# Hybrid transformer layer: attention, pooled mixing, gating and a convolutional feed-forward

A Trainium2 kernel in Tile, and a series of changes to it. Each change is traced through the code, then its result is given.

Engine calls are first recorded as operations in a `Plan`, which schedules them, chooses tile slots and then emits them in the chosen order, with read and write dependences on tiles enforced by semaphores. Most matmul operands are split into a high and a low `F32R` part and multiplied as three products that accumulate in PSUM, with tags `mm`, `tr`, `av` and `sc` sharing the banks. The main stream normalises and projects the input, runs attention and mixes the heads through `wno`, while stream `f` computes the pooling branch and gates and parks results in the DRAM tiles `tdr` and `gdr`. Larger products run in pairs through `seven`, which prepares seven combined weight operands per pair and prefetches part of the next pair's weights, in the order of `SEQ`, into `ahead`. The output projection and then the down projection, which follows the up projection and its convolution, accumulate into `x2`, which `put` stores to `out`.

## The inputs

The reference program's inputs, by name, type and shape:

~~~text
x: float32 [1, 512, 1024]
positions: int32 [1, 512]
mix_norm_g: float32 [1, 1024]
w_in: float32 [1, 1024, 3864]
q_norm_g: float32 [1, 64]
k_norm_g: float32 [1, 3, 64]
cmp_pe: float32 [1, 2, 32, 64]
cmp_w1: float32 [1, 2, 32, 64, 128]
cmp_w2: float32 [1, 2, 128, 64]
pool_w: float32 [1, 4, 128, 128]
pool_scale: float32 [1, 512]
w_pool_out: float32 [1, 512, 1024]
w_nsa_out: float32 [1, 512, 1024]
w_out: float32 [1, 1024, 1024]
ffn_norm_g: float32 [1, 1024]
w_up: float32 [1, 1024, 5632]
conv_w: float32 [1, 3, 2816]
conv_b: float32 [1, 2816]
w_down: float32 [1, 2816, 1024]
~~~

## The kernel

This version passes the check below. Parts that the changes do not touch are left out, as marked.

~~~python
import math
from contextlib import ExitStack, contextmanager
import concourse.bass as bass
import concourse.tile as tile
from concourse import mybir
from concourse._compat import with_exitstack
F32 = mybir.dt.float32
F32R = mybir.dt.float32r
I32 = mybir.dt.int32
AF = mybir.ActivationFunctionType
ALU = mybir.AluOpType
AX = mybir.AxisListType.X
P = 128
T = 512
NT = 4
D = 1024
KD = 8
H = 8
DH = 64
NB = 31
FF = 2816
KF = 22
EPS = 1e-6
BIG = 1e30
INV = [1.0, 0.1939227432012558, 0.03760603070259094, 0.007292664609849453,
       0.0014142135623842478, 0.00027424818836152554, 5.3182957344688475e-05,
       1.0313385246263351e-05]
MAGIC = 12582912.0
# ... lines 29 to 31 left out
PAR = {}
# ... lines 33 to 37 left out
NPAR = _o
CST = {}
_o = 0
for _n, _w in (("ident", 128), ("cmask", 128), ("valid", 4), ("recip", 64), ("inv", 8), ("mask", 512)):
    CST[_n] = (_o, _o + _w)
    _o += _w
NCST = CST["mask"][0]
PAGES = 56
RINGS = {"wraw": 3, "whi": 3, "wlo": 3}
PLAIN = 3
LATE = ((0, 1), (4, 5), (2, 3))
LATEG = ((6, 7),)
WPLAIN = 1
DIRECT = (0, 1, 3)
GROUPS = (0, 4, 8, 12, 16)
AT = (5, 9, 13, 17)
MID = (0, 1, 2, 3)
TRIES = 12
FILL = (128,)
MIXED = 8
STAGE = 110.0
RESERVE = 3
BASE = 5.0
LEAD = 0.1
SWITCH = 0.02
RATE = 331000.0
LANDS = (1.0, 1.0, 1.5, 1.5, 2.0, 2.0)
EXTRA = 0.7
TRIALS = ((0.6, RATE, 0.0), (1.0, RATE, 1.5), (1.6, RATE, 0.5), (1.0, 0.9 * RATE, 1.0))
AHEAD = 2
def _span(x):
    ap = [list(v) for v in x.ap]
    row = ap[0][0] or 1
    p0, f0 = divmod(x.offset, row) if ap[0][1] > 1 else (0, x.offset)
    lo = hi = f0
    for st, n in ap[1:]:
        if st < 0:
            lo += st * (n - 1)
        else:
            hi += st * (n - 1)
    return p0, p0 + ap[0][1], lo, hi + 1
def _cols(x):
    n = 1
    for _, c in list(x.ap)[1:]:
        n *= c
    return n
# ... lines 84 to 86 left out
    def __init__(self, i, eng, stream):
        self.i, self.eng, self.stream = i, eng, stream
        self.calls, self.cost, self.tail, self.land = [], 0.0, 0.0, 0
        self.deps, self.succ, self.allocs, self.tiles = set(), [], [], set()
        self.due, self.port = 0.0, False
class Engine:
    def __init__(self, plan, name):
        self.plan, self.name = plan, name
    def __getattr__(self, method):
        def call(*a, **kw):
            self.plan.note(self.name, method, a, kw)
        return call
class Plan:
    OUT = ("out", "accum_out", "ap")
    FIFO = ("wraw", "whi", "wlo")
    def __init__(self, nc, found):
        self.found, self.made, self.slot = found, [], {}
        self.real = {"PE": nc.tensor, "ACT": nc.scalar, "DVE": nc.vector, "POOL": nc.gpsimd, "SP": nc.sync}
        self.engines = [Engine(self, n) for n in ("PE", "ACT", "DVE", "POOL", "SP")]
        self.ops, self.tag, self.writes, self.reads, self.users = [], {}, {}, {}, {}
        self.caps, self.rank, self.count, self.psum, self.early = {}, {}, {}, set(), {}
        self.fine = set()
        self.stream, self.open, self.after = "m", None, []
        self.span, self.lead, self.base = [0, 0], LEAD, BASE
        self.pinned = []
    def tile(self, pool, shape, dt, name, tag, bufs, psum=False):
        if self.found:
            if tag not in self.caps:
                for i in range(bufs):
                    pool.tile(self.found[2][tag, i], dt, name=tag, tag="%s.%d" % (tag, i), bufs=1)
            at = self.found[1][len(self.made)]
            t = pool.tile(list(shape), dt, name=name, tag="%s.%d" % (tag, at), bufs=1)
        else:
            t = pool.tile(list(shape), dt, name=name, tag=tag, bufs=bufs)
        n = t.tensor.name
        self.made.append((n, list(shape)))
        self.tag[n] = tag
        self.caps[tag] = bufs
        self.users[n] = []
        self.rank[n] = self.count.get(tag, 0)
        self.count[tag] = self.rank[n] + 1
        if psum:
            self.psum.add(n)
        return t
    @contextmanager
    def on(self, stream):
        old, self.stream = self.stream, stream
        yield
        self.stream = old
    @contextmanager
    def unit(self):
        self.open = "new"
        yield
        self.open = None
    @contextmanager
    def behind(self, *ops):
        old, self.after = self.after, list(ops)
        yield
        self.after = old
    def last(self):
        return self.ops[-1]
    def note(self, eng, method, a, kw):
        if self.open is None or self.open == "new":
            op = Op(len(self.ops), eng, self.stream)
# ... lines 151 to 187 left out
    def price(self, eng, method, outs, ins, a, kw):
        n = max(_cols(x) for x in outs + ins)
        if method == "dma_start":
            x = outs[0]
            size = x.ap[0][1] * _cols(x) * 4 if hasattr(x, "ap") else 0
            return (0.87 if eng == "POOL" else 0.45), 0.0, size * (1.75 if kw.get("accum_op") is not None else 1.0)
        if eng == "PE":
            n = _cols(a[2])
            c = max(n / 2250.0 + (0.005 if n < 300 else 0.0), 0.109)
            return c * (2 if method == "matmul" and a[1].dtype == F32 else 1), 0.17, 0
        few = sum(_cols(x) == 1 for x in ins)
        part = eng in ("ACT", "DVE") and outs[0].ap[0][1] < P
        if eng == "ACT":
            c = 0.19 + n * 0.00085 + 0.095 * few
            if a[2] in (AF.Sin,):
                c += 1.28
            if kw.get("accum_out") is not None:
                return 0.30 + n * 0.0008, 0.2, 0
            over = -0.03 if part else 0.115 if any(x.tensor.name in self.psum for x in ins) else 0.1
            return c - over, max(over, 0.0), 0
        if eng == "DVE":
            wide = [x for x in ins if _cols(x) > 1]
            c = 0.155 + 0.06 * few + (0.0006 * n if any(_cols(x) > 64 and x.ap[-1][0] > 16 for x in outs + ins) else 0.0)
            if len(wide) > 1 or method == "tensor_reduce" or any(x.tensor.name in self.psum for x in wide):
                c += n * 0.00105
            else:
                c += n * 0.00054
            return (c + 0.05, 0.0, 0) if part else (c - 0.085, 0.085, 0)
        if method == "memset":
            return 0.1 + n * 0.0008, 0.0, 0
        if method == "tensor_scalar":
            return 0.25 + n * 0.0011, 0.0, 0
        return 0.12 + n * 0.0023, 0.0, 0
    def run(self, key, reserve, land, rate=RATE, extra=EXTRA, fixed=None):
        ops, key = self.ops, list(key)
        for n, i in enumerate(self.pinned):
            key[i] = n - 1e6
        ahead = 0 if fixed else AHEAD
        engs = ("PE", "ACT", "DVE", "POOL", "SP")
        free = {t: [(0.0, "", i) for i in range(c)] for t, c in self.caps.items()}
        slot, got = self.slot if fixed else {}, set()
        nxt = {t: 0 for t in self.FIFO}
        left = {n: len(u) for n, u in self.users.items()}
        clock = dict.fromkeys(engs, 0.0)
        port, now, line = [0.0, ""], [0.0], [0]
# ... lines 233 to 235 left out
        heads = {}
        for o in ops:
            o.left, o.ready, o.start, o.hand, o.lined = len(o.deps), 0.0, None, [], False
            if o.eng == "PE":
                heads.setdefault(o.stream, []).append(o)
            elif not o.left:
                pool[o.eng].append(o)
        at = dict.fromkeys(heads, 0)
        done = {"m": 0.0, "f": 0.0}
        total = {s: sum(o.cost for o in l if s == "f" or self.span[0] <= o.i <= self.span[1]) for s, l in heads.items()}
        order = []
        def finish(o):
            for n in o.tiles:
                left[n] -= 1
                if not left[n]:
                    free[self.tag[n]].append((max(u.fin for u in self.users[n]) + 0.06, n, slot[n][1]))
            for s in o.succ:
# ... lines 253 to 425 left out
    def emit(self):
        for i in self.found[0]:
            o = self.ops[i]
            for method, a, kw in o.calls:
                getattr(self.real[o.eng], method)(*a, **kw)
@with_exitstack
def hybrid_layer(ctx: ExitStack, tc: tile.TileContext, found, first, xT, pos, par, cst, poolw, w1, wa, wb, wf,
# ... lines 433 to 435 left out
    PE, ACT, DVE, POOL, SP = pl.engines
    sb = ctx.enter_context(tc.tile_pool(name="sb", bufs=1))
    ps = ctx.enter_context(tc.tile_pool(name="ps", bufs=1, space=bass.MemoryType.PSUM, reuse_waits="tile"))
    dr = ctx.enter_context(tc.tile_pool(name="dr", bufs=1, space=bass.MemoryType.DRAM))
    ctx.enter_context(tc.manual_schedule())
    def f32(ap):
        return ap.bitcast(F32)
    def page(name, shape=(P, T), dt=F32):
        return pl.tile(sb, shape, dt, name, "pg", PAGES)
    def soon(name, dt=F32):
        t = page(name, dt=dt)
        pl.early[t.tensor.name] = len(pl.early)
        return t
    def keep(name, shape, dt=F32, bufs=1):
        return pl.tile(sb, shape, dt, name, "t_" + name, bufs)
    def bank(tag, shape=(P, T)):
        return pl.tile(ps, shape, F32, tag, tag, {"mm": 2, "tr": 3, "av": 1, "sc": 1}[tag], psum=True)
    def split(dst_hi, dst_lo, src, scale=None):
        if scale is None:
            ACT.activation(dst_hi, src, AF.Copy)
            DVE.tensor_sub(dst_lo, src, f32(dst_hi))
        else:
            ACT.activation(dst_hi, src, AF.Copy, scale=scale)
            DVE.scalar_tensor_tensor(dst_lo, src, scale, f32(dst_hi), op0=ALU.mult, op1=ALU.subtract)
    def split_by_dma(hi, lo, x):
        ACT.activation(lo, x, AF.Copy, scale=-1.0)
        POOL.dma_start(lo, x, accum_op=ALU.add)
        ACT.activation(hi, x, AF.Copy)
    def ring(name, dt=F32):
        return pl.tile(sb, (P, 1024), dt, name, name, RINGS[name])
# ... lines 466 to 479 left out
    def flat(ap):
        return ap.rearrange("p k n -> p (k n)")
    def mm3_by(order, pt, wh, wl, xh, xl):
        for j, k in enumerate(order):
            c = slice(k * P, (k + 1) * P)
            with pl.unit():
                PE.matmul(pt, wh[:, c], xh[k], start=(j == 0), stop=False)
                PE.matmul(pt, wh[:, c], xl[k], start=False, stop=False)
                PE.matmul(pt, wl[:, c], xh[k], start=False, stop=(j == len(order) - 1))
    def mm3(pt, wh, wl, xh, xl, k0, k1, koff=0, nk=None, first=0):
        nk = k1 if nk is None else nk
        for k in range(k0, k1):
            c = slice((k - koff) * P, (k - koff + 1) * P)
            with pl.unit():
                PE.matmul(pt, wh[:, c], xh[k], start=(k == first), stop=False)
                PE.matmul(pt, wh[:, c], xl[k], start=False, stop=False)
                PE.matmul(pt, wl[:, c], xh[k], start=False, stop=(k == nk - 1))
# ... lines 497 to 510 left out
    def C(n):
        return cs[:, CST[n][0]:CST[n][1]]
    def R(n):
        return pr[:, PAR[n][0]:PAR[n][1]]
# ... lines 515 to 518 left out
    ng = R("ng").rearrange("p (a b) -> p a b", a=4)
    convw = R("convw").rearrange("p (a b) -> p a b", a=KF)
    pe = R("pe").rearrange("p (a b) -> p a b", a=2)
    w2 = R("w2").rearrange("p (a b) -> p a b", a=2)
    x0 = pl.tile(sb, (P, 8 + T), F32, "x0", "ptc", 1)
    mixg = x0[:, 0:8]
    POOL.memset(ones, 1.0)
    HALF = T // 2
    ACT.dma_start(x0[:, 0:8 + HALF], first[:, 0:8 + HALF])
    ACT.activation(warm, ones[:, 0:1], AF.Square)
    warmed = bank("mm")
    for i in range(7):
        PE.matmul(warmed[:, 0:P], ones, ones, start=(i == 0), stop=(i == 6))
    xr, xh, xl = [None] * KD, [None] * KD, [None] * KD
    acc = page("acc")
    psq = [bank("tr") for _ in range(3)] + [bank("av")]
    pskt = bank("sc", (P, 2, 2, 256))
    wak = [None] * KD
    def load_x(k):
        xr[k] = page("xr") if k else x0[:, 8:]
        if k:
            SP.dma_start(xr[k], xT[k])
    def round_a(k):
        wh, wl = wak[k]
        for a, b, s, e in ((xh, wh, False, False), (xl, wh, False, False), (xh, wl, False, k == KD - 1)):
            for t in range(NT):
                part_a(a[k], b, t, (1, 0), s, e)
    def part_a(x, w, t, parts, s, e):
        st = x[:, t * P:(t + 1) * P]
        with pl.unit():
            for q in parts:
                if q:
                    PE.matmul(psq[t], st, w[:, 0:512], start=s, stop=e)
                else:
                    PE.matmul(pskt[:, t // 2, t % 2], st, w[:, 512:768], start=s and t % 2 == 0, stop=e,
                              skip_group_check=True)
    def round_0():
        wh, wl = wak[0]
        for ts in ((0, 1), (2, 3)):
            for q in (0, 1):
                for t in ts:
                    part_a(xh[0], wh, t, (q,), True, False)
                if ts[0] == q == 0:
                    with pl.unit():
                        for n in FILL:
                            PE.matmul(warmed[:, 0:n], ones, ones[:, 0:n], start=True, stop=True)
            for t in ts:
                part_a(xl[0], wh, t, (1, 0), False, False)
        for t in range(NT):
            part_a(xh[0], wl, t, (1, 0), False, False)
    def square_x(k):
        if k == 0:
            ACT.activation(acc, xr[k], AF.Square)
        else:
            sq = page("sq")
            ACT.activation(sq, xr[k], AF.Square)
            DVE.tensor_add(acc, acc, sq)
    rb = keep("rb", (P, T))
    def norm_rstd(acc_tile, dst, tag):
        pt = bank(tag)
        with pl.unit():
            for t in range(NT):
                PE.matmul(pt[:, t:t + 1], acc_tile[:, t * P:(t + 1) * P], ones[:, 0:1], start=True, stop=True)
        v = page("nrv", (P, 2, NT))
        DVE.tensor_scalar(v[:, 0], pt[:, 0:NT], 1.0 / D, EPS, op0=ALU.mult, op1=ALU.add)
        rsqrt(dst, v[:, 0], v[:, 1])
    def bcast_rstd(col, dst, tag):
# ... lines 586 to 588 left out
        pt = bank(tag)
        with pl.unit():
            for t in range(NT):
                PE.matmul(pt[:, t * P:(t + 1) * P], ones, dg[:, t], start=True, stop=True)
        ACT.activation(dst, pt, AF.Copy)
    small = page("small", (P, 6, 48))
    load_x(0)
    for k in range(KD):
        if 0 < k < KD - 1:
            load_x(k + 1)
        xh[k], xl[k] = page("xh", dt=F32R), page("xl", dt=F32R)
        if k:
            split(xh[k], xl[k], xr[k], mixg[:, k:k + 1])
            wak[k] = weights(wa[k], 768, "v")
        else:
            raw, wak[0] = ring("wraw"), (ring("whi", F32R), ring("wlo", F32R))
            for c in (slice(512, 768), slice(0, 512)):
                SP.dma_start(raw[:, c], wa[0][:, c])
                pl.pinned.append(pl.last().i)
                if not c.start:
                    SP.dma_start(x0[:, 8 + HALF:], first[:, 8 + HALF:])
                    pl.pinned.append(pl.last().i)
                DVE.tensor_copy(wak[0][0][:, c], raw[:, c])
            cast = pl.last()
            for c in (slice(0, HALF), slice(HALF, T)):
                ACT.activation(xh[0][:, c], xr[0][:, c], AF.Copy, scale=mixg[:, 0:1])
                with pl.behind(cast):
                    DVE.scalar_tensor_tensor(xl[0][:, c], xr[0][:, c], mixg[:, 0:1], f32(xh[0][:, c]), op0=ALU.mult, op1=ALU.subtract)
            DVE.tensor_sub(wak[0][1][:, :768], raw[:, :768], f32(wak[0][0][:, :768]))
            load_x(1)
        if k == 6:
            for j in range(KD):
                square_x(j)
            norm_rstd(acc, rstd, "mm")
            DVE.tensor_scalar_mul(rhalf, rstd, 0.5)
        if k:
            round_a(k)
        else:
            round_0()
        if k == 1:
            SP.dma_start(ps_i, pos)
            SP.dma_start(cs, cst[:, :NCST])
            SP.dma_start(cmask, cst[:, NCST:])
            SP.dma_start(pr, par)
    rope = keep("rope", (P, 2, 5, 2, 8))
# ... lines 634 to 636 left out
    A, KQ, KH, KL = (ang[:, i] for i in range(4))
# ... lines 638 to 650 left out
    DVE.tensor_scalar(KQ, KQ, -1.0, math.pi / 2, op0=ALU.mult, op1=ALU.add)
    with pl.unit():
        ACT.activation(rope[:, 1, :, 1], A, AF.Sin)
        ACT.activation(rope[:, 0, :, 0], KQ, AF.Sin)
        ACT.activation(warm, ones[:, 0:1], AF.Exp)
    sines = pl.last()
    DVE.tensor_copy(rope[:, 0, :, 1], rope[:, 0, :, 0])
    DVE.tensor_scalar_mul(rope[:, 1, :, 0], rope[:, 1, :, 1], -1.0)
# ... lines 659 to 676 left out
    for c, (k0, k1) in enumerate(((0, 3), (3, 6), (6, 8))):
        raw = ring("wraw")
        SP.dma_start(raw[:, :(k1 - k0) * 280], flat(wb[:, k0:k1]))
        for j in range(k1 - k0):
            home = ("pp", 10) if len(bw) < 5 else ("pt", 6)
            hi, lo = (pl.tile(sb, (P, 280), F32R, n, home[0], home[1]) for n in ("bh", "bl"))
# ... lines 683 to 729 left out
    QT, KT = {}, {}
    def halves_of(dst, c, src):
        o = 64 - c
        ACT.activation(dst[c:c + 64], src, AF.Copy)
        DVE.tensor_sub(dst[o:o + 64], src, f32(dst[c:c + 64]))
# ... lines 735 to 762 left out
    def feature(i, hi, lo):
        wh, wl = weights(flat(wf[i]), 1024)
        pt = bank("mm")
        mm3(pt, wh, wl, hi, lo, 0, KD)
        return pt
    KC = {}
    gpy, thn = [None] * 8, [None] * 8
    tdr = [pl.tile(dr, (P, T), F32, "tdr", "tdr", 8) for _ in range(8)]
    gdr = [pl.tile(dr, (P, T), F32, "gdr", "gdr", 8) for _ in range(8)]
# ... lines 772 to 774 left out
    with pl.on("f"):
        for i in range(2):
# ... lines 777 to 782 left out
            for a in range(2):
# ... lines 784 to 786 left out
                KC[i, a] = pl.tile(sb, (P, 8, 2, 64), F32R, "kcs", ("ptc", "t_cst")[a], 1)
                split(KC[i, a][:, :, 0], KC[i, a][:, :, 1], b)
        def pool_in(gi):
            w = 2 << gi
            pt = feature(2 + gi, xh, xl)
            u = page("u")
            DVE.tensor_mul(u, pt, rb)
            src = u
            for lvl in range(gi + 1):
                dst, sh = page("ps"), 1 << lvl
                DVE.tensor_copy(dst[:, 0:sh], src[:, 0:sh])
                DVE.tensor_add(dst[:, sh:], src[:, sh:], src[:, :T - sh])
                src = dst
            m = page("pm")
            DVE.scalar_tensor_tensor(m[:, w:], src[:, w:], 1.0 / w, u[:, w:], op0=ALU.mult, op1=ALU.subtract)
            DVE.tensor_mul(m[:, 0:w], src[:, 0:w], recip[:, gi, 0:w])
            DVE.tensor_sub(m[:, 0:w], m[:, 0:w], u[:, 0:w])
            pooled[gi] = (page("pmh", dt=F32R), page("pml", dt=F32R))
            split(*pooled[gi], m)
        def gate(lst, f, base):
            pt = feature(base + f, xh, xl)
            lst[f] = page("th")
            DVE.tensor_mul(lst[f], pt, rb)
            ACT.activation(lst[f], lst[f], AF.Tanh, scale=0.5)
            if lst is thn:
                SP.dma_start(tdr[f], thn[f])
        def mix(gi):
            hi, lo = pooled[gi]
            pt = bank("mm")
            with pl.unit():
                PE.matmul(pt, pwh[:, gi], hi, start=True, stop=False)
                PE.matmul(pt, pwh[:, gi], lo, start=False, stop=False)
                PE.matmul(pt, pwl[:, gi], hi, start=False, stop=True)
            yh_, yl_ = page("yph", dt=F32R), page("ypl", dt=F32R)
            split(yh_, yl_, pt, pscale[:, gi:gi + 1])
            yph.append(yh_)
            ypl.append(yl_)
        def pool_out(c):
            wh, wl = weights(wpo[c].rearrange("p a k n -> p (a k n)"), 1024)
            for f in (2 * c, 2 * c + 1):
                o = (f % 2) * 512
                pt = bank("mm")
                mm3(pt, wh[:, o:o + 512], wl[:, o:o + 512], yph, ypl, 0, 4)
                if f in sum(LATEG, ()):
                    gpy[f] = page("po")
                    ACT.activation(gpy[f], pt, AF.Copy)
                else:
                    DVE.scalar_tensor_tensor(gpy[f], gpy[f], 1.0, pt, op0=ALU.add, op1=ALU.mult)
                SP.dma_start(gdr[f], gpy[f])
        gate(thn, 6, 14)
        pw = page("pw", (P, 4, P))
        with pl.behind(turned[1]):
            SP.dma_start(pw, poolw)
        split(pwh, pwl, pw)
        pool_in(0)
        gate(thn, 7, 14)
        pool_in(1)
        mix(0)
        gate(gpy, 0, 6)
        pool_in(2)
        mix(1)
        gate(gpy, 1, 6)
        pool_in(3)
        mix(2)
        gate(gpy, 2, 6)
        mix(3)
        pool_out(0)
        gate(gpy, 3, 6)
        pool_out(1)
        gate(gpy, 4, 6)
        gate(gpy, 5, 6)
        pool_out(2)
        pool_out(3)
    chid = []
    twice = page("twice", (P, 64))
    DVE.tensor_add(twice, ident[:, 0:64], ident[:, 64:128])
    for i in range(2):
        w1s = []
        for j in range(4):
            w1t = pl.tile(sb, (P, T), F32, "w1", "pp", 10)
# ... lines 867 to 873 left out
        for q in range(4):
            with pl.unit():
                for l in range(4 * q, 4 * q + 4):
                    c, m = KC[i, l // 8], P - l // 8
# ... lines 878 to 881 left out
        pt = bank("tr")
        with pl.unit():
            for z in range(2):
                PE.matmul(pt[:, 0:64], four[:, z], twice, start=(z == 0), stop=(z == 1))
# ... lines 886 to 893 left out
    def compress_out(i):
        pk = bank("tr")
        PE.matmul(pk[0:64, 0:64], chid[i].rearrange("p g n -> p (g n)"), w2[:, i], start=True, stop=True)
        return pk
# ... lines 898 to 924 left out
    def compress_kt():
        pt = bank("tr")
        with pl.unit():
            for s in range(2):
                PE.transpose(pt[:, s * 64:(s + 1) * 64], f32(ks[:, s].rearrange("p a d -> p (a d)")),
                             ident[0:64, 0:64])
        ACT.activation(kcm_.rearrange("p g s n -> p s g n"), pt[:, 0:128].rearrange("p (s g n) -> p s g n", s=2, g=2), AF.Copy)
    cps, cst_ = {}, {}
    PTc = {g: pl.tile(sb, (P, 2, T), F32R, "ptc", "ptc", 1) for g in range(2)}
# ... lines 934 to 961 left out
    def cmp_transpose(g):
# ... lines 963 to 968 left out
        for r in range(2):
            ACT.activation(PTc[g][:, r], pts[r].rearrange("p a b -> p (a b)"), AF.Copy)
    Pt, PT, po, Oraw = {}, {}, {}, {}
    Oh = [page("oh", dt=F32R) for _ in range(4)]
    Ol = [page("ol", dt=F32R) for _ in range(4)]
    def scores(h, i):
        g, hh = divmod(h, 4)
        n = i + 1
        pt = bank("sc", (P, 4, 2, P)) if n > 2 else bank("tr", (P, 2, 2, P))
        with pl.unit():
            for j in range(0, n, 2):
                m = min(2, n - j)
                for s in range(2):
                    PE.matmul(pt[:, j:j + m], QT[h % 2, i][:, h // 2], KT[s, j // 2, g][:, :m], start=(s == 0),
                              stop=(s == 1))
        sm = keep("asm", (P, 3, 2), bufs=4)
        if n > 2:
            pp = [pl.tile(sb, (P, T), F32, "pp", "pp", 10)[:, :n * P].rearrange("p (j k) -> p j k", k=P) for _ in range(2)]
        else:
            x = pl.tile(sb, (P, T), F32, "pp", "pp", 10).rearrange("p (b j k) -> p b j k", b=2, k=P)
            pp = [x[:, b, :n] for b in range(2)]
        for b in range(2):
            DVE.tensor_tensor_reduce(out=pp[b], in0=pt[:, 0:n, b], in1=mask[:, NT - n:NT], scale=1.0,
                                     scalar=3.0e38, op0=ALU.add, op1=ALU.min, accum_out=sm[:, 0, b:b + 1])
        for b in range(2):
            ACT.activation(pp[b], pp[b], AF.Exp, bias=sm[:, 0, b:b + 1], scale=-1.0,
                           accum_out=sm[:, 1, b:b + 1])
        DVE.reciprocal(sm[:, 2], sm[:, 1])
        for b in range(2):
            POOL.tensor_scalar(pp[b], pp[b], sm[:, 2, b:b + 1], gates[:, i, 3 * h + 1 + b:3 * h + 2 + b],
                               op0=ALU.mult, op1=ALU.mult)
            Pt[h, b, i] = pp[b]
    BLOCKS = (((0, 0), (0, 1), (0, 2), (0, 3)), ((1, 1), (1, 2), (1, 3)),
              (None, (3, 3), (2, 2), (2, 3)))
    PZ = [[page("pz", dt=F32R) for _ in range(2)] for _ in range(2)]
    with pl.behind(turned[3]):
        for z in PZ:
            for zz in z:
                POOL.memset(f32(zz[:, 0:P]), 0.0)
    def transposes(h, *parts):
        pts = []
        with pl.unit():
            for b, r in parts:
                pts.append(bank("tr"))
                for c, ji in enumerate(BLOCKS[r]):
                    if ji:
                        PE.transpose(pts[-1][:, c * P:(c + 1) * P], Pt[h, b, ji[1]][:, ji[0]], ident)
        for (b, r), pt in zip(parts, pts):
            hi, lo = PZ[b] if r == 2 else (pl.tile(sb, (P, T), F32R, "pt", "pt", 6) for _ in range(2))
            s = slice(P if r == 2 else 0, len(BLOCKS[r]) * P)
            split(hi[:, s], lo[:, s], pt[:, s])
            a = PT.setdefault((h, b), ([None] * 3, [None] * 3))
            a[0][r], a[1][r] = hi, lo
    def av(h, b):
        g = h // 4
        hi, lo = PT[h, b]
        if b == 0:
            po[h] = bank("av")
        o = po[h]
        parts = [(0, 0, 0, 0), (1, 0, 1, 128), (2, 256, 2, 256), (2, 0, 3, 256)]
        if b == 1:
            PE.matmul(o, vst[:, g, h // 2 % 2], PTc[g][:, h % 2], start=False, stop=False)
# ... lines 1031 to 1034 left out
            def low():
                PE.matmul(o[:, t0:], v.rearrange("p a d -> p (a d)"), lo[r][:, s:s + n], start=False, stop=False)
# ... lines 1037 to 1067 left out
        def nxt(i):
            if h + 1 < H:
                scores(h + 1, i)
# ... lines 1071 to 1081 left out
    def any_bank():
        turn[0] += 1
        return bank(("mm", "tr", "tr", "mm", "tr", "av")[turn[0] % 6])
    H2 = T // 2
    LO, HI = slice(0, H2), slice(H2, T)
    def sums_of(b1, b2):
        ta, tb = page("ta"), page("tb")
        DVE.tensor_sub(ta[:, :H2], b1[:, :H2], b1[:, H2:])
        DVE.scalar_tensor_tensor(ta[:, H2:], ta[:, :H2], -1.0, b2[:, H2:], op0=ALU.mult, op1=ALU.subtract)
        DVE.tensor_sub(tb[:, :H2], b2[:, H2:], b1[:, H2:])
        DVE.scalar_tensor_tensor(tb[:, H2:], ta[:, H2:], -1.0, b2[:, :H2], op0=ALU.mult, op1=ALU.subtract)
        return ta, tb
    def back(x):
        n = x.ap[1][1]
        return bass.AP(tensor=x.tensor, offset=x.offset + n - 1, ap=[list(x.ap[0]), [-1, n]])
    def product(bank_, a, b, k0, nk=4, ks=None):
        ah, al = a
        bh, bl = b
        for k in ks or range(nk):
            c = slice(k * P, (k + 1) * P)
            with pl.unit():
                for j, (w, x) in enumerate(((ah, bh), (ah, bl), (al, bh))):
                    PE.matmul(back(bank_[:, :H2]), w[:, c], back(x(k)), start=k0 and k == 0 and j == 0,
                              stop=k == nk - 1 and j == 2, skip_group_check=True)
    def raws(w, row, first, second, when):
        r1, r2 = soon("r1")[:, :w], soon("r2")[:, :w]
        with pl.behind(*when):
            SP.dma_start(r1, first)
            SP.dma_start(r2, second)
        return w, row, r1, r2
    SEQ = ([("g", i) for i in range(len(LATE + LATEG))] + [("o", p) for p in range(WPLAIN, 4)] + [("u", f) for f in range(PLAIN, KF)] + [("d", p) for p in range(4)])
    def raws_of(key, sooner=0):
        kind, i = key
        when = begun[-1 - sooner:][:1]
        if kind == "o":
            return raws(512, flat(wout[i]), flat(wout[i + 4, :, 0:4]), flat(wout[i + 4, :, 4:8]), when)
        if kind == "g":
            a, b = (wf[(14 if i < len(LATE) else 6) + f] for f in (LATE + LATEG)[i])
            return raws(512, flat(a), flat(b[:, 0:4]), flat(b[:, 4:8]), when)
        if kind == "u":
            return raws(512, flat(wup[i, 0]), flat(wup[i, 1, :, 0:4]), flat(wup[i, 1, :, 4:8]), when)
        return raws(384, flat(wdz[2 * i, :, 0:6]), flat(wdz[2 * i + 1, :, 0:3]), flat(wdz[2 * i + 1, :, 3:6]), when)
    ahead = []
    def seven(key, pre=False):
        if not ahead:
            ahead.append(raws_of(key))
        w, row, r1, r2 = ahead.pop()
        if pre:
            rl, rh = soon("ra"), soon("rb")
            with pl.behind(*begun[-1:]):
                SP.dma_start(rl, row[:, :w])
                SP.dma_start(rh, row[:, w:])
        else:
            rg = ring("wraw")[:, :2 * w]
            SP.dma_start(rg, row)
            rl, rh = rg[:, :w], rg[:, w:]
        n = SEQ.index(key) + 1
        if n < len(SEQ):
            ahead.append(raws_of(SEQ[n], {"g": 3, "o": 3}.get(key[0], 0)))
        def pair():
            return soon("sh", F32R)[:, :w], soon("sl", F32R)[:, :w]
        def summed(x):
            lo, hi = soon("sl", F32R)[:, :w], soon("sh", F32R)[:, :w]
            split_by_dma(hi, lo, x)
            return hi, lo
        if pre:
            a11, a12 = pair(), pair()
            split(*a11, rl)
            split(*a12, rh)
        else:
            a1 = ring("whi", F32R)[:, :2 * w], ring("wlo", F32R)[:, :2 * w]
            split(*a1, rg)
            a11, a12 = (tuple(q[:, i * w:(i + 1) * w] for q in a1) for i in range(2))
        s3 = soon("s3")[:, :w]
        DVE.tensor_add(s3, rl, r1)
        h5 = summed(r2)
        DVE.tensor_add(r1, r1, r2)
        h3 = summed(s3)
        DVE.tensor_add(rl, rl, r1)
        h1 = summed(r1)
        h2 = pair()
        split(*h2, rl)
        DVE.tensor_add(rh, rh, rl)
        h4 = summed(rh)
        return [a11, a12, h1, h2, h3, h4, h5]
    def seven_into(o0, o1, w, mv, nk, done, last, scale=None):
        a11, a12, h1, h2, h3, h4, h5 = w
        bx, by = any_bank(), any_bank()
        def add(o, half, b, c):
            if scale:
                DVE.scalar_tensor_tensor(o[:, half], b[:, :H2], c * scale, o[:, half], op0=ALU.mult, op1=ALU.add)
                return
            (DVE.tensor_add if c > 0 else DVE.tensor_sub)(o[:, half], o[:, half], b[:, :H2])
# ... lines 1175 to 1201 left out
            def end():
                product(by, h5, mv(3, 1), False, nk)
                add(o1, LO, by, -1)
                done(1, LO)
            return end
        return rest()
    def homes():
        l = [pl.tile(sb, (P, T), F32R, "zs", "pt", 6) for _ in range(6)]
        for n in ("ptc", "t_cst"):
            x = pl.tile(sb, (P, 2, T), F32R, "zs", n, 1)
            l += [x[:, 0], x[:, 1]]
        l += [pl.tile(sb, (P, T), F32R, "zs", "t_" + n, 1) for n in ("vst", "mask", "oraw", "ot")]
# ... lines 1214 to 1218 left out
    for k in range(4):
        u = [page("xu"), page("xu")]
        for x, j in zip(u, (k, k + 4)):
            with pl.behind(marks[-20]):
                SP.dma_start(x, xT[j])
            if k < 4:
                ACT.activation(x, x, AF.Copy, scale=mixg[:, j:j + 1])
            else:
                DVE.tensor_scalar_mul(x, x, mixg[:, j:j + 1])
        for i, x in enumerate(sums_of(*u)):
            wx[k, i] = spare.pop(0), spare.pop(0)
            with pl.behind(tail):
                (split)(*wx[k, i], x)
    def movx(i, half):
        c = slice(half * H2, (half + 1) * H2)
        if i < 2:
            return tuple((lambda k, q=q: q[k + 4 * i][:, c]) for q in (xh, xl))
        return tuple((lambda k, j=j: wx[k, i - 2][j][:, c]) for j in range(2))
    gheld, glate = [], {}
    def gate_pair(i):
        a11, a12, h1, h2, h3, h4, h5 = seven(("g", i), False)
        bx, by, bq = any_bank(), any_bank(), any_bank()
        half = page("u1")
        u2, u3 = half[:, :H2], half[:, H2:]
        g, y = (page("th") for _ in range(2))
        for f, x in zip((LATE + LATEG)[i], (g, y)):
            (thn if i < len(LATE) else glate)[f] = x
        product(bx, a11, movx(0, 0), True)
        begun.append(pl.last())
        ACT.activation(by[:, :H2], bx[:, :H2], AF.Copy)
        more = list(gheld)
        del gheld[:]
        if more:
            more[0]()
        else:
            product(bq, h1, movx(2, 0), True)
        product(by, h2, movx(2, 1), False)
        ACT.activation(u2, by[:, :H2], AF.Copy)
        if more:
            more[1]()
            product(bq, h1, movx(2, 0), True)
        product(bx, a12, movx(1, 0), False)
        DVE.tensor_mul(g[:, LO], bx[:, :H2], rb[:, LO])
        product(by, h3, movx(3, 0), False)
        ACT.activation(u3, by[:, :H2], AF.Copy)
        DVE.tensor_add(y[:, HI], bq[:, :H2], u3)
        DVE.tensor_mul(y[:, HI], y[:, HI], rb[:, HI])
        def end1():
            product(by, h5, movx(3, 1), False)
            DVE.tensor_mul(y[:, LO], by[:, :H2], rb[:, LO])
            ACT.activation(y, y, AF.Tanh, scale=-0.5)
        def end2():
            product(bq, h4, movx(1, 1), False)
            DVE.tensor_add(g[:, HI], bq[:, :H2], u2)
            DVE.tensor_mul(g[:, HI], g[:, HI], rb[:, HI])
            ACT.activation(g, g, AF.Tanh, scale=0.5)
        gheld.extend((end1, end2))
    turn[0] = 1
    for i in range(len(LATE + LATEG)):
        gate_pair(i)
    tail = pl.last()
    mh, ml, nots, ms = [None] * KD, [None] * KD, [], {}
    zs, zl_ = {}, {}
    spare = homes()
    def m_sums(k):
        for i, x in enumerate(sums_of(ms[k], ms[k + 4])):
            zs[k, i], zl_[k, i] = spare.pop(0), spare.pop(0)
            (split_by_dma if False else split)(zs[k, i], zl_[k, i], x)
    if 1 and WPLAIN < 4:
        pre["o", WPLAIN] = seven(("o", WPLAIN), True)
    for ci, c in enumerate((0, 2, 1, 3)):
        wh, wl = weights(wno[c].rearrange("p a k n -> p (a k n)"), 1024, "vvvv"[ci])
        for f in (2 * c, 2 * c + 1):
            o = (f % 2) * 512
            pt = any_bank()
            mm3(pt, wh[:, o:o + 512], wl[:, o:o + 512], Oh, Ol, 0, 4)
            if gheld:
                gheld.pop(0)()
            nots.append(pl.last())
            m = ms[f] = thn[f] if f in sum(LATE, ()) else page("tn")
            with pl.behind(marks[-30] if f in (0, 1, 4, 5) else tail):
                if f not in sum(LATE, ()):
                    SP.dma_start(m, tdr[f])
            DVE.scalar_tensor_tensor(m, m, 1.0, pt, op0=ALU.add, op1=ALU.mult)
            if f in ():
                POOL.dma_start(m, gdr[f], accum_op=ALU.add)
            else:
                gp = page("gp")
                with pl.behind(tail):
                    SP.dma_start(gp, gdr[f])
                if f in glate:
                    DVE.scalar_tensor_tensor(gp, glate[f], 1.0, gp, op0=ALU.add, op1=ALU.mult)
                DVE.tensor_add(m, m, gp)
            mh[f], ml[f] = page("mh", dt=F32R), page("ml", dt=F32R)
            (split_by_dma if f in () else split)(mh[f], ml[f], m)
            if f > 3 and WPLAIN < 4:
                m_sums(f - 4)
            if len(nots) > 2:
                tail = nots[-3]
    def movm(i, half):
        c = slice(half * H2, (half + 1) * H2)
        if i < 2:
            return tuple((lambda k, q=q: q[k + 4 * i][:, c]) for q in (mh, ml))
        return tuple((lambda k, q=q: q[k, i - 2][:, c]) for q in (zs, zl_))
    x2, gh, gl = [None] * KD, [None] * KD, [None] * KD
    acc = page("acc")
    ffng = R("ffng")
# ... lines 1326 to 1335 left out
    for p in range(4):
        if p == 2 and WPLAIN == 4:
            pre["u", PLAIN] = seven(("u", PLAIN), True)
        for f in (p, p + 4):
            x2[f] = pl.tile(sb, (P, T), F32, "x2", "pp", 10)
# ... lines 1341 to 1352 left out
            def done(i, c, p=p):
                if c == (HI, LO)[i]:
                    take(p + 4 * i)
# ... lines 1356 to 1367 left out
    tt, t2 = ([x[:, 0], x[:, 1], y] for x, y in
              ((pl.tile(sb, (P, 2, T), F32R, "th", n, 1), pl.tile(sb, (P, T), F32R, "th", "t_" + m, 1))
               for n, m in (("ptc", "vst"), ("t_cst", "mask"))))
    tt.append(page("th", dt=F32R))
    t3 = [pl.tile(sb, (P, T), F32R, n, "t_" + n, 1) for n in ("oraw", "ot")]
    b11 = [[pl.tile(sb, (P, T), F32R, "nh", "pt", 6) for _ in range(2)] for _ in range(2)]
    def halves(k):
# ... lines 1375 to 1380 left out
        nh[k + 4] = pl.tile(sb, (P, T), F32R, "nh", "pt", 6) if k < 2 else page("nh", dt=F32R)
        nl[k + 4] = pl.tile(sb, (P, T), F32R, "nl", "pp", 10) if k < 2 else page("nl", dt=F32R)
# ... lines 1383 to 1394 left out
    def convolve(f, t, g, c):
        ACT.activation(t[:, c], g[:, c], AF.Identity, scale=convw[:, f, 2:3], bias=convb[:, f:f + 1])
        for i in (1, 2):
            a, b = max(c.start, i), c.stop
            DVE.scalar_tensor_tensor(t[:, a:b], g[:, a - i:b - i], convw[:, f, 2 - i:3 - i], t[:, a:b], op0=ALU.mult, op1=ALU.add)
        ACT.activation(t[:, c], t[:, c], AF.Silu)
    zh, zl, ylast, last = {}, {}, {}, []
    LAST = GROUPS[-1]
# ... lines 1403 to 1416 left out
    def movy(i, half, base=GROUPS[-1]):
        c = slice(half * H2, (half + 1) * H2)
        if i < 2:
            return tuple((lambda k, q=q: q[base + 2 * k + i][:, c]) for q in (yh, yl))
        return tuple((lambda k, q=q: q[base + 2 * k + 1, i - 2][:, c]) for q in (zh, zl))
    def mid_pair(g, c):
# ... lines 1423 to 1442 left out
        def mv(i, half):
            return movy(i, half, GROUPS[g])
        def step(x, w, m, first, o, half, sign):
            product(x, w, m, first, 2)
            if o is None:
                ACT.activation(b1[:, :H2], x[:, :H2], AF.Copy)
            else:
                (DVE.tensor_add if sign > 0 else DVE.tensor_sub)(o[:, half], o[:, half], x[:, :H2])
# ... lines 1451 to 1483 left out
    def mov(i, half):
        if i == 0:
            return (lambda k: nh[k]), (lambda k: nl[k])
        if i == 1:
            return tuple((lambda k, q=q: q[k + 4][:, half * H2:(half + 1) * H2]) for q in (nh, nl))
        return tuple((lambda k, q=q: q[k, i - 2][:, half * H2:(half + 1) * H2]) for q in (th, tl))
    held = []
    def finish():
        while held:
            held.pop(0)()
# ... lines 1494 to 1500 left out
        def step():
            if mids:
                mids.pop(0)()
# ... lines 1504 to 1523 left out
        def left():
            product(bx, a12, mov(1, 0), False)
            ACT.activation(g[:, :H2], bx[:, :H2], AF.Copy)
            step()
        def right():
            product(by, h3, mov(3, 0), False)
            ACT.activation(u3, by[:, :H2], AF.Copy)
            DVE.tensor_add(y[:, H2:], bq[:, :H2], u3)
# ... lines 1532 to 1580 left out
    def put(f, c):
        if f > 5:
            SP.dma_start(out[f, :, c], x2[f][:, c])
        elif c == (LO if f % 2 else HI):
            SP.dma_start(out[f], x2[f])
    def d_pair(p):
        a11, a12, h1, h2, h3, h4, h5 = seven(("d", p))
        bx, by, bq = any_bank(), any_bank(), any_bank()
        o = x2[2 * p], x2[2 * p + 1]
        def step(b, w, m, first, i, c, sign, end=True):
            product(b, w, m, first, 3)
            if i is None:
# ... lines 1593 to 1616 left out
_INS = ["first", "xT", "pos", "par", "cst", "poolw", "w1", "wa", "wb", "wf", "wpo", "wno", "wout", "wup", "wdz"]
def _layout(x, positions, mix_norm_g, w_in, q_norm_g, k_norm_g, cmp_pe, cmp_w1, cmp_w2, pool_w,
# ... lines 1619 to 1622 left out
    A = {}
# ... lines 1624 to 1631 left out
    def cols(a, n):
        return f(a)[0].reshape(n, P).T
    def stack2(a):
        return a.reshape(16, 2, DH, -1).transpose(1, 2, 0, 3).reshape(P, 16, -1)
# ... lines 1636 to 1668 left out
    def tiles(w):
        k, m = w.shape
        return w.reshape(k // P, P, m // P, P).transpose(2, 1, 0, 3)
# ... lines 1672 to 1680 left out
def kernel(**inputs):
# ... lines 1682 to 1688 left out
    for _ in range(2):
        nc = _bacc.Bacc("TRN2", target_bir_lowering=False, num_devices=1)
        args = [nc.dram_tensor(n, a.shape, _mybir.dt.from_np(a.dtype), kind="ExternalInput").ap()
                for n, a in arrays.items()]
        args.append(nc.dram_tensor("out", (KD, P, T), F32, kind="ExternalOutput").ap())
# ... lines 1694 to 1699 left out
~~~

## The check

Each version is built for the chip and then run in the instruction-level simulator with its race detector on. The run must end, and the outputs must be finite and agree with the reference within bounds. A version can fail by a data race (a PSUM bank conflict among them), a semaphore race, a deadlock, NaN or inf, wrong values, a read of memory that it has not written, or a refusal by the build. The simulator fills memory that was never written with NaN and refuses most reads of bytes that still belong to an earlier tile. Tile gives a tile its slot at its first write; tiles of one tag take their slots in the order in which the code first writes them, while other ready work may be reordered; a deadlock over slots is found when the kernel is built.

## Change 1, to the kernel above

~~~diff
--- before.py
+++ after.py
@@ -46,7 +46,6 @@
 RINGS = {"wraw": 3, "whi": 3, "wlo": 3}
 PLAIN = 3
 LATE = ((0, 1), (4, 5), (2, 3))
-LATEG = ((6, 7),)
 WPLAIN = 1
 DIRECT = (0, 1, 3)
 GROUPS = (0, 4, 8, 12, 16)
@@ -215,8 +214,6 @@
             return (c + 0.05, 0.0, 0) if part else (c - 0.085, 0.085, 0)
         if method == "memset":
             return 0.1 + n * 0.0008, 0.0, 0
-        if method == "tensor_scalar":
-            return 0.25 + n * 0.0011, 0.0, 0
         return 0.12 + n * 0.0023, 0.0, 0
     def run(self, key, reserve, land, rate=RATE, extra=EXTRA, fixed=None):
         ops, key = self.ops, list(key)
@@ -827,22 +824,18 @@
                 o = (f % 2) * 512
                 pt = bank("mm")
                 mm3(pt, wh[:, o:o + 512], wl[:, o:o + 512], yph, ypl, 0, 4)
-                if f in sum(LATEG, ()):
-                    gpy[f] = page("po")
-                    ACT.activation(gpy[f], pt, AF.Copy)
-                else:
-                    DVE.scalar_tensor_tensor(gpy[f], gpy[f], 1.0, pt, op0=ALU.add, op1=ALU.mult)
+                DVE.scalar_tensor_tensor(gpy[f], gpy[f], 1.0, pt, op0=ALU.add, op1=ALU.mult)
                 SP.dma_start(gdr[f], gpy[f])
         gate(thn, 6, 14)
+        gate(thn, 7, 14)
         pw = page("pw", (P, 4, P))
         with pl.behind(turned[1]):
             SP.dma_start(pw, poolw)
         split(pwh, pwl, pw)
         pool_in(0)
-        gate(thn, 7, 14)
+        gate(gpy, 0, 6)
         pool_in(1)
         mix(0)
-        gate(gpy, 0, 6)
         pool_in(2)
         mix(1)
         gate(gpy, 1, 6)
@@ -856,6 +849,8 @@
         gate(gpy, 4, 6)
         gate(gpy, 5, 6)
         pool_out(2)
+        gate(gpy, 6, 6)
+        gate(gpy, 7, 6)
         pool_out(3)
     chid = []
     twice = page("twice", (P, 64))
@@ -995,8 +990,8 @@
                            accum_out=sm[:, 1, b:b + 1])
         DVE.reciprocal(sm[:, 2], sm[:, 1])
         for b in range(2):
-            POOL.tensor_scalar(pp[b], pp[b], sm[:, 2, b:b + 1], gates[:, i, 3 * h + 1 + b:3 * h + 2 + b],
-                               op0=ALU.mult, op1=ALU.mult)
+            DVE.tensor_scalar(pp[b], pp[b], sm[:, 2, b:b + 1], gates[:, i, 3 * h + 1 + b:3 * h + 2 + b],
+                              op0=ALU.mult, op1=ALU.mult)
             Pt[h, b, i] = pp[b]
     BLOCKS = (((0, 0), (0, 1), (0, 2), (0, 3)), ((1, 1), (1, 2), (1, 3)),
               (None, (3, 3), (2, 2), (2, 3)))
@@ -1109,14 +1104,14 @@
             SP.dma_start(r1, first)
             SP.dma_start(r2, second)
         return w, row, r1, r2
-    SEQ = ([("g", i) for i in range(len(LATE + LATEG))] + [("o", p) for p in range(WPLAIN, 4)] + [("u", f) for f in range(PLAIN, KF)] + [("d", p) for p in range(4)])
+    SEQ = ([("g", i) for i in range(len(LATE))] + [("o", p) for p in range(WPLAIN, 4)] + [("u", f) for f in range(PLAIN, KF)] + [("d", p) for p in range(4)])
     def raws_of(key, sooner=0):
         kind, i = key
         when = begun[-1 - sooner:][:1]
         if kind == "o":
             return raws(512, flat(wout[i]), flat(wout[i + 4, :, 0:4]), flat(wout[i + 4, :, 4:8]), when)
         if kind == "g":
-            a, b = (wf[(14 if i < len(LATE) else 6) + f] for f in (LATE + LATEG)[i])
+            a, b = (wf[14 + f] for f in LATE[i])
             return raws(512, flat(a), flat(b[:, 0:4]), flat(b[:, 4:8]), when)
         if kind == "u":
             return raws(512, flat(wup[i, 0]), flat(wup[i, 1, :, 0:4]), flat(wup[i, 1, :, 4:8]), when)
@@ -1234,15 +1229,14 @@
         if i < 2:
             return tuple((lambda k, q=q: q[k + 4 * i][:, c]) for q in (xh, xl))
         return tuple((lambda k, j=j: wx[k, i - 2][j][:, c]) for j in range(2))
-    gheld, glate = [], {}
+    gheld = []
     def gate_pair(i):
         a11, a12, h1, h2, h3, h4, h5 = seven(("g", i), False)
         bx, by, bq = any_bank(), any_bank(), any_bank()
         half = page("u1")
         u2, u3 = half[:, :H2], half[:, H2:]
         g, y = (page("th") for _ in range(2))
-        for f, x in zip((LATE + LATEG)[i], (g, y)):
-            (thn if i < len(LATE) else glate)[f] = x
+        thn[LATE[i][0]], thn[LATE[i][1]] = g, y
         product(bx, a11, movx(0, 0), True)
         begun.append(pl.last())
         ACT.activation(by[:, :H2], bx[:, :H2], AF.Copy)
@@ -1274,7 +1268,7 @@
             ACT.activation(g, g, AF.Tanh, scale=0.5)
         gheld.extend((end1, end2))
     turn[0] = 1
-    for i in range(len(LATE + LATEG)):
+    for i in range(len(LATE)):
         gate_pair(i)
     tail = pl.last()
     mh, ml, nots, ms = [None] * KD, [None] * KD, [], {}
@@ -1306,8 +1300,6 @@
                 gp = page("gp")
                 with pl.behind(tail):
                     SP.dma_start(gp, gdr[f])
-                if f in glate:
-                    DVE.scalar_tensor_tensor(gp, glate[f], 1.0, gp, op0=ALU.add, op1=ALU.mult)
                 DVE.tensor_add(m, m, gp)
             mh[f], ml[f] = page("mh", dt=F32R), page("ml", dt=F32R)
             (split_by_dma if f in () else split)(mh[f], ml[f], m)
~~~

The change drops `LATEG` and `glate`, computes `gpy[6]` and `gpy[7]` through `gate` ahead of `pool_out(3)`, and moves the scaling of `pp[b]` from `POOL` to `DVE`. Two things are to be checked: whether the last pair's closures in `gheld` finish `thn[2]` and `thn[3]` before the `wno` loop reads them, and whether `SEQ` lists exactly the keys that `seven` is called with, in order.

Each `gate_pair` ends with `gheld.extend((end1, end2))`; the next one copies both into `more`, clears `gheld` and runs them. With three pairs, pair 0 closes inside pair 1 and pair 1 inside pair 2. Pair 2 leaves `end1`, which finishes `y` (`thn[3]`), and `end2`, which finishes `g` (`thn[2]`). The `wno` loop visits `f` as 0, 1, 4, 5, 2, 3, 6, 7 and runs `gheld.pop(0)()` once per trip while any remain. The closures run in trips one and two, and `thn[2]` and `thn[3]` are read in trips five and six, so both are finished.

`SEQ` now begins with `("g", 0)` to `("g", 2)`, then `("o", 1)`. The calls are `gate_pair` for `range(len(LATE))`, which is 0 to 2, and then `seven(("o", WPLAIN), True)` with `WPLAIN` 1, so each pop from `ahead` gets its own key's tiles.

`gate(gpy, 6, 6)` and `gate(gpy, 7, 6)` precede `pool_out(3)`, which multiplies by them before storing `gdr[6]` and `gdr[7]`. Nothing remains for `glate` to supply.

Verdict: it passes the check.

Result: the version passed the check.

## Change 2, on top of change 1

~~~diff
--- before.py
+++ after.py
@@ -601,10 +601,8 @@
             raw, wak[0] = ring("wraw"), (ring("whi", F32R), ring("wlo", F32R))
             for c in (slice(512, 768), slice(0, 512)):
                 SP.dma_start(raw[:, c], wa[0][:, c])
-                pl.pinned.append(pl.last().i)
-                if not c.start:
-                    SP.dma_start(x0[:, 8 + HALF:], first[:, 8 + HALF:])
-                    pl.pinned.append(pl.last().i)
+                if c.start:
+                    ACT.dma_start(x0[:, 8 + HALF:], first[:, 8 + HALF:])
                 DVE.tensor_copy(wak[0][0][:, c], raw[:, c])
             cast = pl.last()
             for c in (slice(0, HALF), slice(HALF, T)):
~~~

The change issues the load of the second half of `x0` from `ACT` instead of `SP` and stops pinning the first loads through `pl.pinned`. Two things are to be checked: whether the `ACT.activation` that writes the second half of `xh[0]` waits for that load, and whether the schedule stays valid, with `raw` loaded before its casts, when `pl.pinned` is empty.

`x0` has 520 columns. The earlier `ACT.dma_start(x0[:, 0:8 + HALF], ...)` fills columns 0 to 263. The moved call fills 264 to 519, once, because `c.start` is 512 in the first trip and 0 in the second. `xr[0]` is `x0[:, 8:]`, so the `ACT.activation` for `slice(HALF, T)` reads columns 264 to 519. It is recorded after the load of the same bytes, so the framework makes it wait on the load's semaphore. The Trainium skill, "DMA: Bandwidth & Descriptors", states that the full 16 means all data has landed, so the wait holds although the load is issued from `ACT`.

In `run`, the loop over `self.pinned` only overwrites `key[i]`; an empty list gives zero trips and leaves the keys as passed. What admits an operation off the PE at the outset is `elif not o.left`, with `o.left` set from `len(o.deps)`. Each `DVE.tensor_copy(wak[0][0][:, c], raw[:, c])` reads the slice that the preceding `SP.dma_start(raw[:, c], wa[0][:, c])` writes. That dependence, whatever the keys are, puts each load before its cast.

Verdict: it passes the check.

Result: the version passed the check.

## Change 3, to the kernel above

~~~diff
--- before.py
+++ after.py
@@ -1274,7 +1274,7 @@
             ACT.activation(g, g, AF.Tanh, scale=0.5)
         gheld.extend((end1, end2))
     turn[0] = 1
-    for i in range(len(LATE + LATEG)):
+    for i in range(len(LATE)):
         gate_pair(i)
     tail = pl.last()
     mh, ml, nots, ms = [None] * KD, [None] * KD, [], {}
@@ -1306,8 +1306,6 @@
                 gp = page("gp")
                 with pl.behind(tail):
                     SP.dma_start(gp, gdr[f])
-                if f in glate:
-                    DVE.scalar_tensor_tensor(gp, glate[f], 1.0, gp, op0=ALU.add, op1=ALU.mult)
                 DVE.tensor_add(m, m, gp)
             mh[f], ml[f] = page("mh", dt=F32R), page("ml", dt=F32R)
             (split_by_dma if f in () else split)(mh[f], ml[f], m)
~~~

The change runs `gate_pair` only for the pairs of `LATE` and removes the multiply by `glate[f]`, while `LATEG`, `SEQ` and `pool_out` stay as they were. Two things are to be checked: whether the tiles that `seven` pops from `ahead` belong to the key it was called with, and whether what is loaded from `gdr[6]` and `gdr[7]` has been gated before it is added to `m`.

`seven` pops `ahead` without comparing it with `key`, then appends `raws_of(SEQ[n])` for the entry after `key`. `SEQ` still lists `("g", 0)` to `("g", 3)` before `("o", 1)`. The last `gate_pair` call is now `i` 2, and its `seven` appends the tiles of `("g", 3)`. The next call is `seven(("o", WPLAIN), True)`, key `("o", 1)`. It pops `row` from `wf[12]` and `r1`, `r2` from `wf[13]`, where `wout[1]` and `wout[5]` belong. Both kinds have width 512, so every shape fits. It then appends `("o", 2)`, and the sequence is aligned again.

`pool_out` still takes the branch `if f in sum(LATEG, ())` for 6 and 7, so `gdr[6]` and `gdr[7]` hold bare copies of `pt`. The multiply by `glate[f]` is gone, so `m` for 6 and 7 receives an ungated term. This is a second fault; the wrong weights are met first, since that `seven` call stands before the `wno` loop.

Pair 1 of the output projection serves `x2[1]` and `x2[5]`. Both receive products with gate weights, and `put` stores them to `out[1]` and `out[5]`.

Verdict: it gives wrong values.

Result: the version gave wrong values.

~~~text
output 0 (1, 512, 1024): relative error 4.297e-01 (under 2e-2 is asked for); farthest at (0, 304, 685): -2.2665531635284424 for 2.342710494995117
~~~
